# A change to a kernel

A Trainium2 kernel in raw Bass. Each change is traced through the code before it is run; then its result is given, and at the end why.

## The inputs

From the reference program:

~~~python
D_MODEL = 2048
BATCH = 1
SEQ = 256
DEPTH = 2
HEAD_DIM = 128
N_Q_HEADS = 8
N_KV_HEADS = 2
GQA_GROUP = N_Q_HEADS // N_KV_HEADS
N_MEM_HEADS = 4
MEM_TOKENS = 256
SGU_GROUPS = 4
SGU_CHUNK = 128
Q_BLOCK = 128
GRID_W = 64
ROPE_THETA = 10000.0
N_BRANCH = 3
EPS = 1e-6
D_FF = -(-8 * D_MODEL // (3 * 256)) * 256
SGU_WIDTH = SGU_GROUPS * HEAD_DIM
Q_WIDTH = N_Q_HEADS * HEAD_DIM
KV_WIDTH = N_KV_HEADS * HEAD_DIM
MEM_WIDTH = N_MEM_HEADS * HEAD_DIM
GATE_WIDTH = N_BRANCH * D_MODEL
IN_WIDTH = 2 * SGU_WIDTH + Q_WIDTH + 2 * KV_WIDTH + MEM_WIDTH + GATE_WIDTH
SPLIT_IDX = [2 * SGU_WIDTH,
             2 * SGU_WIDTH + Q_WIDTH,
             2 * SGU_WIDTH + Q_WIDTH + KV_WIDTH,
             2 * SGU_WIDTH + Q_WIDTH + 2 * KV_WIDTH,
             2 * SGU_WIDTH + Q_WIDTH + 2 * KV_WIDTH + MEM_WIDTH]
kernel_name = "hybrid_gated_sgu_gqa_memxattn_encoder"
_drawn_inputs = setup_inputs
def setup_inputs(seed: int = 0) -> dict:
    key = jax.random.key(seed)
    ks = jax.random.split(key, 24)
    f32 = jnp.float32
    def nrm(k, shape, fan_in):
        return jax.random.normal(k, shape, f32) * (fan_in ** -0.5)
    def gain(k, shape):
        return 1.0 + 0.05 * jax.random.normal(k, shape, f32)
    L = DEPTH
    return {
        "x": jax.random.normal(ks[0], (BATCH, SEQ, D_MODEL), f32),
        "mem": jax.random.normal(ks[1], (BATCH, MEM_TOKENS, D_MODEL), f32),
        "norm_mix": gain(ks[2], (L, D_MODEL)),
        "w_in": nrm(ks[3], (L, D_MODEL, IN_WIDTH), D_MODEL),
        "gate_b": 0.01 * jax.random.normal(ks[4], (L, N_BRANCH, D_MODEL), f32),
        "sgu_norm": gain(ks[5], (L, HEAD_DIM)),
        "sgu_w": nrm(ks[6], (L, SGU_GROUPS, SGU_CHUNK, SGU_CHUNK), SGU_CHUNK),
        "sgu_b": 1.0 + 0.05 * jax.random.normal(ks[7], (L, SGU_GROUPS, SGU_CHUNK), f32),
        "q_norm": gain(ks[8], (L, HEAD_DIM)),
        "k_norm": gain(ks[9], (L, HEAD_DIM)),
        "mem_norm": gain(ks[10], (L, D_MODEL)),
        "w_mem_kv": nrm(ks[11], (L, D_MODEL, 2 * MEM_WIDTH), D_MODEL),
        "mq_norm": gain(ks[12], (L, HEAD_DIM)),
        "mk_norm": gain(ks[13], (L, HEAD_DIM)),
        "w_br_sgu": nrm(ks[14], (L, SGU_WIDTH, D_MODEL), SGU_WIDTH),
        "w_br_attn": nrm(ks[15], (L, Q_WIDTH, D_MODEL), Q_WIDTH),
        "w_br_mem": nrm(ks[16], (L, MEM_WIDTH, D_MODEL), MEM_WIDTH),
        "w_out": nrm(ks[17], (L, D_MODEL, D_MODEL), D_MODEL),
        "norm_ffn": gain(ks[18], (L, D_MODEL)),
        "w_gate_up": nrm(ks[19], (L, D_MODEL, 2 * D_FF), D_MODEL),
        "w_down": nrm(ks[20], (L, D_FF, D_MODEL), D_FF),
    }
def setup_inputs(seed=0):
    import zlib
    import numpy as np
    out = dict(_drawn_inputs(seed))
    spreads = {}
    factors = {'gate_b': 8.0,
     'q_norm': 8.0,
     'k_norm': 8.0,
     'mem_norm': 8.0,
     'mq_norm': 8.0,
     'mk_norm': 8.0}
    for name, (base, spread) in spreads.items():
        noise = np.random.default_rng([zlib.crc32(name.encode()), seed]).standard_normal(out[name].shape)
        drawn = base * np.exp(spread * noise) if base else spread * noise
        out[name] = __import__('jax').numpy.asarray(drawn.astype(out[name].dtype))
    for name, factor in factors.items():
        out[name] = (out[name] * factor).astype(out[name].dtype)
    return out
~~~

## The kernel

This version passes the check below. Parts that the changes do not touch are left out, as marked.

~~~python
from contextlib import ExitStack
import numpy as np
import concourse.bass as bass
from concourse import mybir
F32 = mybir.dt.float32
F32R = mybir.dt.float32r
I32 = mybir.dt.int32
ALU = mybir.AluOpType
ACT = mybir.ActivationFunctionType
AX_X = mybir.AxisListType.X
P = 128
DEPTH = 2
D = 2048
SEQ = 256
TB = SEQ // P
HD = 128
# ... lines 17 to 20 left out
D_FF = 5632
# ... lines 22 to 26 left out
COLS = 512
KT = D // P
UNIT_KT = 4
HALF_KT = 2
UNIT = UNIT_KT * COLS
HALF = HALF_KT * COLS
NC = D // COLS
FULL = KT // HALF_KT
RAW_SLOTS = 4
DMA_RING = 2048
SPLIT_SLOTS = 4
ACT_GROUPS = D_FF // COLS
PART = 4
LAST = ACT_GROUPS - 2 * PART
SQ = 32
QUADS = P // SQ
MEMROW_UNIT, XT_UNIT, X_UNIT = RAW_SLOTS + 2, RAW_SLOTS + 3, 3 * RAW_SLOTS
TR_Y0 = 6 + NC
U_AT, U_OUT = 18, 38
# ... lines 46 to 51 stand in the diff
def units_of(w, chunk):
    k = w.shape[0] // (UNIT_KT * P)
    return (w[:, chunk * COLS:(chunk + 1) * COLS].reshape(k, UNIT_KT, P, COLS)
            .transpose(0, 2, 1, 3).reshape(k, P, UNIT))
def layer_stream(w_in, w_mem, w_sgu, w_attn, w_mbr, w_out, w_gu, w_down):
    z = [0, 1, 4, 5, 2, 3]
    g = [[(w_in, len(z) + NC * b + c) for c in range(NC)] for b in range(N_BRANCH)]
    order = [(w_mem, 0), (w_mem, 1)] + [(w_in, c) for c in z] + g[0] + [g[1][0]]
# ... lines 60 to 66 left out
    early, late = w_gu[:EARLY * COLS], w_gu[EARLY * COLS:]
    order += [(early, 0), (early, ACT_GROUPS), (late, 0), (late, ACT_GROUPS)]
    for j0, n in PARTS:
        for j in range(j0, j0 + n):
            if j > 0:
# ... lines 72 to 79 stand in the diff
            order += [(w_down[j0 * COLS:], c) for c in range(2, NC)]
# ... lines 81 to 86 stand in the diff
    for j_ in range(j0_, j0_ + n_):
        FFN_ORDER += [("b", j_)] + ([("a", j_ + 1)] if j_ + 1 < ACT_GROUPS else [])
    FFN_ORDER += [(p_, c_) for c_ in range(NC)]
FFN_ACC = {name: (2, 0, 1)[i % 3] for i, name in enumerate(FFN_ORDER)}
LAST_ACC = FFN_ACC[len(PARTS) - 1, NC - 1]
V_MEM, V_MIX, V_FFN, V_MQ, V_MK, V_SGUB = 0, KT, 2 * KT, 3 * KT, 3 * KT + 1, 3 * KT + 2
N_VEC = V_SGUB + SGU_G
HEADS_AT = 8 * FULL
POOL_FROM, POOL_TO = HEADS_AT + (NC + 1 + 9) * FULL, HEADS_AT + (NC + 1 + 9 + 2 + NC) * FULL + 12
BIAS_FREE = [HEADS_AT + FULL * c + 4 for c in range(1, NC + 1)]
# ... lines 97 to 107 stand in the diff
    def add(self, name, k=1):
        self.n[name] = self.n.get(name, 0) + k
    def at(self, name, more=0, times=1):
        return self.n.get(name, 0) * times + more
def trunk(nc, weights, x_in, xT_in, mem_in, memT_in, vecs_in, gains_in, sguT_in, rope_in, bias_in, out):
    with ExitStack() as ctx:
        def sb(name, shape, dt=F32):
            return ctx.enter_context(nc.sbuf_tensor(name, shape, dt))
        def psum(name, shape):
            return ctx.enter_context(nc.psum_tensor(name, shape, F32))
        def sem(name):
            return ctx.enter_context(nc.semaphore(name))
        raw = sb("raw", [P, RAW_SLOTS, UNIT])
        w_hi = sb("w_hi", [P, SPLIT_SLOTS, HALF], F32R)
        w_lo = sb("w_lo", [P, SPLIT_SLOTS, HALF], F32R)
        a_hi = sb("a_hi", [P, KT, SEQ], F32R)
        a_lo = sb("a_lo", [P, KT, SEQ], F32R)
        b_hi = sb("b_hi", [P, KT, SEQ], F32R)
        b_lo = sb("b_lo", [P, KT, SEQ], F32R)
# ... lines 127 to 140 stand in the diff
        stats = sb("stats", [P, 192])
# ... lines 142 to 147 stand in the diff
        uT = rows[:, R_V, :, :].rearrange("p t n -> p (t n)").rearrange("p (k s) -> p k s", k=SGU_G)
        yT = [rows[:, r, :, :].rearrange("p t n -> p (t n)").rearrange("p (k s) -> p k s", k=4)
              for r in (R_MQ, R_KV, R_Q, R_TMP)]
        v_rows = rows[:, R_KV, :, N_KV * HD:COLS]
# ... lines 152 to 161 left out
        den = stats[:, 84:88].rearrange("p (b t) -> p b t", t=TB)
        inv = stats[:, 88:92].rearrange("p (b t) -> p b t", t=TB)
        roles = [((a_hi, a_lo), (b_hi, b_lo)), ((b_hi, b_lo), (a_hi, a_lo))]
# ... lines 165 to 170 stand in the diff
        hi_ready, lo_ready, half_used = sem("hi_ready"), sem("lo_ready"), sem("half_used")
        pool_lo = sem("pool_lo")
        taken = [sem(f"taken{i}") for i in range(3)]
        tr_done, tr_free = sem("tr_done"), sem("tr_free")
        op_hi = sem("op_hi")
        heads_turned, u_turned = sem("heads_turned"), sem("u_turned")
        mem_ready, head_ready = sem("mem_ready"), sem("head_ready")
        rows_ready = sem("rows_ready")
        sig_ready = sem("sig_ready")
        sgu_done, sums_done, rs_ready = sem("sgu_done"), sem("sums_done"), sem("rs_ready")
        mem_loaded = [sem(f"mem_loaded{s}") for s in range(FULL)]
        second_loaded = [sem(f"second_loaded{s}") for s in range(RAW_SLOTS)]
        quarter_loaded, first_hi, first_ready = sem("quarter_loaded"), sem("first_hi"), sem("first_ready")
        first_op = sem("first_op")
        tail_ready = sem("tail_ready")
        y_turned, y_ready = sem("y_turned"), sem("y_ready")
        xT_loaded, h_ready = sem("xT_loaded"), sem("h_ready")
        x_loaded, memrow_loaded = sem("x_loaded"), sem("memrow_loaded")
        vecs_loaded, rope_loaded, layer_loaded = sem("vecs_loaded"), sem("rope_loaded"), sem("layer_loaded")
        bias_loaded, bias_used = [sem("bias_loaded0"), sem("bias_loaded1")], sem("bias_used")
        ident_ready = sem("ident_ready")
        scored, low_ready, exp_done = sem("scored"), sem("low_ready"), sem("exp_done")
        inv_ready, prob_ready = sem("inv_ready"), sem("prob_ready")
# ... lines 194 to 200 stand in the diff
            return m[:, TB * (a % 2):TB * (a % 2) + TB, :]
        def value_kt(a):
            return MEM_V_KT + a if a < N_MEM else KV_V_KT + (a - N_MEM) // GROUP
# ... lines 204 to 209 left out
        def columns(c):
            return slice(c * COLS, (c + 1) * COLS) if isinstance(c, int) else bass.ds(c * COLS, COLS)
# ... lines 212 to 215 left out
        def _(sp):
            stream = weights.rearrange("l u p n -> (l u) p n")
            def load_memory(s):
                kt = slice(s * HALF_KT, (s + 1) * HALF_KT)
# ... lines 220 to 226 stand in the diff
                sp.dma_start(raw[:, s, :], stream[u]).then_inc(raw_loaded[s], 16)
            sp.dma_start(raw[:, 0, 0:COLS], stream[0, :, 0:COLS]).then_inc(raw_loaded[0], 16)
            sp.dma_start(raw[:, 0, COLS:HALF], stream[0, :, COLS:HALF]).then_inc(quarter_loaded, 16)
            for s in range(RAW_SLOTS):
                if s > 0:
                    sp.dma_start(raw[:, s, 0:HALF], stream[s, :, 0:HALF]).then_inc(raw_loaded[s], 16)
                    load_memory(2 * s)
                sp.dma_start(raw[:, s, HALF:], stream[s, :, HALF:]).then_inc(second_loaded[s], 16)
# ... lines 235 to 250 left out
            for c in range(NC - 1):
                sp.wait_ge(x_final, c + 1)
                sp.dma_start(out_rows[:, :, columns(c)], x[:, :, columns(c)]).then_inc(stored, 16)
            sp.wait_ge(x_final, NC)
            sp.dma_start(out_rows[:, 0, columns(NC - 1)], x[:, 0, columns(NC - 1)]).then_inc(stored, 16)
            sp.wait_ge(x_final, NC + 1)
            sp.dma_start(out_rows[:, 1, D - COLS:D - COLS // 2], x[:, 1, D - COLS:D - COLS // 2]).then_inc(stored, 16)
            sp.wait_ge(stored, 16 * (NC - 1 + TB + 1))
        @block.gpsimd
        def _(pool):
# ... lines 261 to 277 left out
            def split_to(position):
                while n.n.get("half", 0) < position:
                    h = n.n.get("half", 0)
# ... lines 281 to 287 stand in the diff
            pool.wait_ge(half_used, FULL)
            pool.sem_inc(load_step, 1)
            pool.dma_start(rope[:, :, :, :], rope_in).then_inc(rope_loaded, 16)
            for layer in range(DEPTH):
                pool.wait_ge(scored, n.at("head", 1))
                pool.sem_inc(load_step, 1)
                pool.dma_start(sguT, sguT_in[layer]).then_inc(layer_loaded, 16)
# ... lines 295 to 301 stand in the diff
                    if a in (3, 7, 11):
                        load_bias(2 + a // 4, layer)
# ... lines 304 to 310 stand in the diff
            def half(acc_i, hi, lo, kt, first, last):
                at = n.at("half")
                slot = at % SPLIT_SLOTS
                for k in range(HALF_KT):
                    if at == 0 and k == 0:
                        pe.wait_ge(first_op, 1)
                        pe.wait_ge(first_ready, 1)
                    elif k == 0 and on_pool(at):
                        pe.wait_ge(pool_lo, pool_before(at + 1))
                    elif k == 0 or at == 0:
                        pe.wait_ge(lo_ready, at + 1 - pool_before(at + 1))
                    if at == 0 and k == 1:
                        pe.wait_ge(mem_ready, 1)
                    wh = w_hi[:, slot, k * COLS:(k + 1) * COLS]
                    wl = w_lo[:, slot, k * COLS:(k + 1) * COLS]
                    for t in range(TB):
                        o = acc[acc_i][:, t, :]
                        tok = slice(t * P, (t + 1) * P)
                        pe.matmul(o, hi[:, kt + k, tok], wh, start=first and k == 0, stop=False)
                        pe.matmul(o, hi[:, kt + k, tok], wl, start=False, stop=False)
                        mm = pe.matmul(o, lo[:, kt + k, tok], wh, start=False, stop=last and k == HALF_KT - 1)
                mm.then_inc(half_used, 1)
                n.add("half")
            def last_pair(acc_i, hi, lo, kt):
                at = n.at("half")
                for t in range(TB):
                    o = acc[acc_i][:, t, :]
                    tok = slice(t * P, (t + 1) * P)
                    for h in range(2):
                        if t == 0:
                            pe.wait_ge(lo_ready, at + h + 1 - pool_before(at + h + 1))
                        for k in range(HALF_KT):
                            wh = w_hi[:, (at + h) % SPLIT_SLOTS, columns(k)]
                            wl = w_lo[:, (at + h) % SPLIT_SLOTS, columns(k)]
                            row = kt + h * HALF_KT + k
                            pe.matmul(o, hi[:, row, tok], wh, start=False, stop=False)
                            pe.matmul(o, hi[:, row, tok], wl, start=False, stop=False)
                            mm = pe.matmul(o, lo[:, row, tok], wh, start=False, stop=h == 1 and k == HALF_KT - 1)
                    if t == 0:
# ... lines 350 to 355 stand in the diff
                    n.add(f"acc{acc_i}")
                for h in range(first, halves if upto is None else upto):
                    if h in need:
                        pe.wait_ge(tr_free, n.at("tr", 1 - need[h]))
                    half(acc_i, hi, lo, kt + h * HALF_KT, h == 0, h == halves - 1)
            def transposes(src, blocks=4):
                pe.wait_ge(tr_free, n.at("tr", 1))
# ... lines 363 to 376 left out
            def wait_taken(acc_i):
                pe.wait_ge(taken[acc_i], n.at(f"acc{acc_i}", 1))
            def head_scores(a):
                if a >= 2:
                    pe.wait_ge(exp_done, n.at("head", -1))
                for t in range(TB):
# ... lines 383 to 387 left out
                    mm = pe.matmul(scores[:, a % 2, t * SEQ:(t + 1) * SEQ], q_, k_, start=True, stop=True)
                mm.then_inc(scored, 1)
                n.add("head")
            def head_turn(a):
                pe.wait_ge(prob_ready, n.at("turned", 1))
                if a == 0:
                    pe.wait_ge(tr_free, n.at("tr", 1))
# ... lines 395 to 402 left out
            def head_values(a):
# ... lines 404 to 409 left out
                hi, lo = B
                for k in range(TB):
# ... lines 412 to 415 left out
                    mm = pe.matmul(o, v_hi, probT(lo, a)[:, k, :], start=False, stop=k == TB - 1)
                mm.then_inc(oT_done, 1)
# ... lines 418 to 422 left out
            for layer in range(DEPTH):
                A, B = roles[layer]
# ... lines 425 to 446 left out
                for g in range(SGU_G):
                    mm = pe.matmul(acc[2][:, g // 2, g % 2 * SEQ:(g % 2 + 1) * SEQ],
                                   sguT[:, g * P:(g + 1) * P], rows[:, R_V, :, g * HD:(g + 1) * HD],
                                   start=True, stop=True)
                mm.then_inc(sgu_done, 1)
# ... lines 452 to 495 left out
                first, second = FFN_ACC["a", 0], FFN_ACC["b", 0]
# ... lines 497 to 500 left out
                for p, (j0, groups) in enumerate(PARTS):
                    for j in range(j0, j0 + groups):
                        if j > 0:
                            chunk(FFN_ACC["b", j], *A)
                        n.add("tr")
                        if j + 1 < ACT_GROUPS:
# ... lines 507 to 515 stand in the diff
                        chunk(acc_of[1], *B, halves=halves, upto=halves - 2)
                        chunk(acc_of[0], *B, halves=halves, first=halves - 2, need={halves - 2: 0})
                        chunk(acc_of[1], *B, halves=halves, first=halves - 2)
                        for c in range(2, NC):
                            if layer < DEPTH - 1 or c < NC - 1:
# ... lines 521 to 525 left out
        def _(act):
            n = Counts()
            act.dma_start(vecs_all[:, :, :], vecs_in).then_inc(vecs_loaded, 16)
            for s in range(2):
                kt = slice(s * HALF_KT, (s + 1) * HALF_KT)
# ... lines 531 to 547 stand in the diff
                n.add("tr")
                act.wait_ge(tr_done, n.at("tr"))
            def op_gain(hi, kt0, gain):
                wait_tr()
# ... lines 552 to 566 left out
            def op_plain(hi):
                wait_tr()
                act.activation(hi, tr[:, :, :], ACT.Copy).then_inc(op_hi, 1)
            def turn_out(dst, scale=1.0, blocks=4):
                wait_tr()
                act.activation(dst, tr[:, 0:blocks, :], ACT.Copy, scale=scale).then_inc(tr_free, 1)
            def take_out(acc_i, r, func, sums=None, spare=None):
# ... lines 574 to 583 left out
                last.then_inc(taken[acc_i], 1)
                n.add(f"acc{acc_i}")
            def wait_taken(acc_i):
                n.add(f"acc{acc_i}")
                act.wait_ge(taken[acc_i], n.at(f"acc{acc_i}", 1))
# ... lines 589 to 599 left out
            def head_pT(a):
# ... lines 601 to 603 left out
                act.activation(probT(m_hi, a), pT_ps, ACT.Copy).then_inc(pT_hi, 1)
                n.add("pT")
            def head_out(a):
                act.wait_ge(oT_done, n.at("oT", 1))
                act.activation(m_hi[:, head_kt(a), :], oT_ps[:, a % 2, :], ACT.Copy).then_inc(op_hi, 1)
# ... lines 609 to 611 left out
            for layer in range(DEPTH):
                (h_hi, h_lo), (m_hi, m_lo) = roles[layer]
                if layer == 0:
                    act.wait_ge(ident_ready, 1)
                    act.activation(stats[:, 110:111], prob_b[:, 0, 0:1], ACT.Copy)
                    act.wait_ge(raw_loaded[0], 16)
                    act.activation(w_hi[:, 0, 0:COLS], raw[:, 0, 0:COLS], ACT.Copy).then_inc(first_hi, 1)
                    act.wait_ge(vecs_loaded, 16)
                    act.wait_ge(mem_loaded[0], 16)
                    for kt in range(HALF_KT):
                        act.activation(b_hi[:, kt, :], memT[:, kt, :], ACT.Copy,
                                       scale=vecs_all[:, 0, V_MEM + kt:V_MEM + kt + 1]).then_inc(op_hi, 1)
# ... lines 624 to 629 stand in the diff
                    split(4)
                    act.wait_ge(memrow_loaded, 16)
                    row_sums(mem_rows, 0, ss_mem)
# ... lines 633 to 721 left out
                def op_y(c):
                    act.wait_ge(y_turned, NC * layer + c + 1)
                    act.activation(m_hi[:, 4 * c:4 * c + 4, :], yT[c], ACT.Copy).then_inc(op_hi, 1)
# ... lines 725 to 754 left out
                def sigmoid_inner(j, ahead=4, behind=4):
                    split(ahead)
                    chunk_done(4)
                    for t in range(TB):
                        last = act.activation(rows[:, R_U, t, :], acc[FFN_ACC["a", j]][:, t, :], ACT.Sigmoid,
                                              scale=rs_ffn[:, t:t + 1])
                    last.then_inc(sig_ready, 1)
                    split(behind)
                split(8)
                act.wait_ge(rs_ready, n.at("layer", 2, 2))
                for p, (j0, groups) in enumerate(PARTS):
                    for j in range(j0, j0 + groups):
                        if j == 0:
                            sigmoid_inner(j, 0, 6)
                        else:
                            if j > j0:
                                sigmoid_inner(j)
                            else:
# ... lines 773 to 781 stand in the diff
                            if layer + 1 < DEPTH and k % 2 == 0:
                                op_mem(layer + 1, k // 2)
                for name in FFN_ORDER:
                    n.add(f"acc{FFN_ACC[name]}")
# ... lines 786 to 791 left out
        def _(dve):
            n = Counts()
            for s in (*taken, tr_free, scored):
                dve.sem_inc(s, 1)
# ... lines 796 to 809 stand in the diff
                n.add("op")
                dve.wait_ge(op_hi, n.at("op"))
            def op_gain(hi, lo, kt0, gain):
                wait_hi()
                for k in range(kt0, kt0 + 4):
                    last = dve.scalar_tensor_tensor(out=lo[:, k, :], in0=tr[:, k - kt0, :],
                                                    scalar=vecs_all[:, layer, gain + k:gain + k + 1],
                                                    in1=hi[:, k, :].bitcast(F32), op0=ALU.mult, op1=ALU.subtract)
                last.then_inc(tr_free, 1)
            def op_first(kt0):
                wait_hi()
                for k in range(kt0, kt0 + 4):
                    last = dve.scalar_tensor_tensor(out=a_lo[:, k, :], in0=xT[:, k, :],
# ... lines 823 to 825 left out
            def op_mem(of, s):
                wait_hi()
                hi, lo = roles[of][1]
                for kt in range(s * HALF_KT, (s + 1) * HALF_KT):
                    last = dve.scalar_tensor_tensor(out=lo[:, kt, :], in0=memT[:, kt, :],
# ... lines 831 to 835 left out
            def x_of(c):
                return x[:, :, columns(c)]
# ... lines 838 to 843 left out
            def turn(of, part):
                if part == 0:
                    dve.drain()
                    dve.wait_ge(tr_free, n.at("tr", 1))
# ... lines 848 to 854 left out
            def op_plain(kt):
                wait_hi()
                dve.tensor_tensor(m_lo[:, kt, :], tr[:, :, :], m_hi[:, kt, :].bitcast(F32), ALU.subtract
                                  ).then_inc(tr_free, 1)
            def rsqrt(out_, sums, width, times=None):
# ... lines 860 to 862 left out
                dve.drain()
                dve.tensor_scalar(b.bitcast(I32), v.bitcast(I32), 1, None, ALU.logical_shift_right)
                dve.drain()
                dve.tensor_scalar(g.bitcast(I32), b.bitcast(I32), -1.0, SEED, ALU.mult, ALU.add)
                for _ in range(3):
                    dve.drain()
                    dve.scalar_tensor_tensor(out=b, in0=g, scalar=-0.5, in1=g, op0=ALU.mult, op1=ALU.mult)
                    dve.drain()
                    dve.tensor_tensor(b, b, v, ALU.mult)
                    dve.drain()
                    last = dve.scalar_tensor_tensor(out=g, in0=b, scalar=1.5, in1=g, op0=ALU.add, op1=ALU.mult)
                if times is not None:
                    dve.drain()
# ... lines 876 to 879 left out
            def head_sums(r, tmp, heads=4):
                dve.tensor_tensor(by_head(tmp, heads), by_head(r, heads), by_head(r, heads), ALU.mult)
                dve.drain()
                dve.tensor_reduce(ss[:, 0:TB * heads].rearrange("p (t h) -> p t h", h=heads), by_head(tmp, heads),
                                  AX_X, ALU.add)
                dve.drain()
# ... lines 886 to 889 left out
            def rotate(r, tmp, tmp2, which, heads, blocks=range(TB)):
# ... lines 891 to 902 left out
                dve.drain()
                for t in blocks:
                    last = dve.tensor_tensor(rows[:, r, t, 0:heads * HD], rows[:, tmp, t, 0:heads * HD],
                                             rows[:, tmp2, t, 0:heads * HD], ALU.add)
                return last
            def rotate_block(r, spare, which, heads, t):
# ... lines 909 to 918 left out
                dve.drain()
                dve.tensor_tensor(rows[:, r, t, 0:heads * HD], rows[:, spare, 0, 0:heads * HD],
                                  rows[:, spare, 1, 0:heads * HD], ALU.add)
            def take_scaled(acc_i, dst, factor):
# ... lines 923 to 925 left out
                last.then_inc(taken[acc_i], 1)
                n.add(f"acc{acc_i}")
            def take_gate(acc_i, dst, k, lead=4):
                chunk_done(lead)
                dve.wait_ge(bias_loaded[k % 2], n.at(f"bias{k % 2}", 16, 16))
                for t in range(TB):
                    last = dve.scalar_tensor_tensor(out=dst[:, t, :], in0=acc[acc_i][:, t, :],
                                                    scalar=rs_x[:, t:t + 1], in1=bias[:, k % 2, :],
                                                    op0=ALU.mult, op1=ALU.add)
                last.then_inc(taken[acc_i], 1)
                dve.drain().then_inc(bias_used, 1)
                n.add(f"acc{acc_i}")
                n.add(f"bias{k % 2}")
            def take_x(acc_i, c):
                xc = x[:, :, columns(c)]
                last = dve.tensor_tensor(xc, acc[acc_i][:, :, :], xc, ALU.add)
                n.add(f"acc{acc_i}")
                return last
            def wait_taken(acc_i):
                n.add(f"acc{acc_i}")
                dve.wait_ge(taken[acc_i], n.at(f"acc{acc_i}", 1))
            def head_max(a):
# ... lines 948 to 950 left out
                dve.drain()
# ... lines 952 to 960 left out
            def values_lo(kt0, heads, src):
                n.add("v")
                dve.wait_ge(v_hi_ready, n.at("v"))
                dve.tensor_tensor(by_token(m_lo, kt0, heads), by_value_head(src),
                                  by_token(m_hi, kt0, heads).bitcast(F32), ALU.subtract).then_inc(v_ready, 1)
# ... lines 966 to 969 left out
            def head_out(a):
                wait_hi()
                dve.tensor_tensor(m_lo[:, head_kt(a), :], oT_ps[:, a % 2, :], m_hi[:, head_kt(a), :].bitcast(F32),
                                  ALU.subtract).then_inc(head_ready, 1)
# ... lines 974 to 986 left out
            for layer in range(DEPTH):
                (h_hi, h_lo), (m_hi, m_lo) = roles[layer]
                if layer == 0:
                    dve.wait_ge(first_hi, 1)
                    dve.tensor_tensor(w_lo[:, 0, 0:COLS], raw[:, 0, 0:COLS], w_hi[:, 0, 0:COLS].bitcast(F32),
                                      ALU.subtract).then_inc(first_ready, 1)
                    dve.wait_ge(vecs_loaded, 16)
                    for kt, done in ((0, first_op), (1, mem_ready)):
                        wait_hi()
                        dve.scalar_tensor_tensor(out=b_lo[:, kt, :], in0=memT[:, kt, :],
                                                 scalar=vecs_all[:, 0, V_MEM + kt:V_MEM + kt + 1],
                                                 in1=b_hi[:, kt, :].bitcast(F32), op0=ALU.mult,
                                                 op1=ALU.subtract).then_inc(done, 1)
                    dve.wait_ge(hi_ready, 1)
# ... lines 1001 to 1006 stand in the diff
                    split(6)
                    n.add("sums")
                    dve.wait_ge(sums_done, n.at("sums"))
# ... lines 1010 to 1022 left out
                    dve.drain()
# ... lines 1024 to 1026 left out
                else:
                    split(4)
                    chunk_done()
                    take_x(LAST_ACC, NC - 1).then_inc(taken[LAST_ACC], 1)
# ... lines 1031 to 1061 left out
                dve.drain()
# ... lines 1063 to 1087 left out
                dve.drain()
                split(1)
                for t in range(TB):
                    for g in range(SGU_G):
                        v_ = rows[:, R_V, t, g * HD:(g + 1) * HD]
                        last = dve.scalar_tensor_tensor(out=v_, in0=v_, scalar=rs[:, 4 * t + g:4 * t + g + 1],
# ... lines 1094 to 1098 left out
                for g in range(SGU_G):
                    u_ = rows[:, R_U, :, g * HD:(g + 1) * HD]
                    sp_ = acc[2][:, g // 2, g % 2 * SEQ:(g % 2 + 1) * SEQ].rearrange("p (t d) -> p t d", t=TB)
                    last = dve.scalar_tensor_tensor(out=u_, in0=sp_, scalar=vecs_all[:, layer, V_SGUB + g:V_SGUB + g + 1],
# ... lines 1103 to 1183 left out
                def op_y(c):
                    wait_hi()
                    dve.tensor_tensor(m_lo[:, 4 * c:4 * c + 4, :], yT[c], m_hi[:, 4 * c:4 * c + 4, :].bitcast(F32),
                                      ALU.subtract).then_inc(y_ready, 1)
                def gates(c):
# ... lines 1189 to 1198 left out
                    dve.tensor_tensor(yc, yc, acc[0][:, :, :], ALU.mult).then_inc(taken[0], 1)
                    n.add("acc0")
                def branch(acc_i, r, c):
                    yc = y_rows[:, :, columns(c)]
                    dve.tensor_tensor(rows[:, r, :, :], rows[:, r, :, :], acc[acc_i][:, :, :], ALU.mult
                                      ).then_inc(taken[acc_i], 1)
                    n.add(f"acc{acc_i}")
                    dve.drain()
                    return dve.tensor_tensor(yc, yc, rows[:, r, :, :], ALU.add)
                for c in range(NC - 1):
# ... lines 1209 to 1215 left out
                    dve.drain()
# ... lines 1217 to 1228 left out
                dve.drain()
# ... lines 1230 to 1236 left out
                take_x(X_ACC[0], 0).then_inc(taken[X_ACC[0]], 1)
# ... lines 1238 to 1241 left out
                take_x(X_ACC[1], 1).then_inc(taken[X_ACC[1]], 1)
# ... lines 1243 to 1250 left out
                for c in range(2, NC):
                    chunk_done()
                    take_x(X_ACC[c], c).then_inc(taken[X_ACC[c]], 1)
# ... lines 1254 to 1262 left out
                dve.drain()
                rsqrt(rs_ffn, ss_sum, D).then_inc(rs_ready, 1)
                def take_inner(acc_i, r):
                    for t in range(TB):
                        last = dve.scalar_tensor_tensor(out=rows[:, r, t, :], in0=acc[acc_i][:, t, :],
                                                        scalar=rs_ffn[:, t:t + 1], in1=rows[:, R_U, t, :],
                                                        op0=ALU.mult, op1=ALU.mult)
                    last.then_inc(taken[acc_i], 1)
                    n.add(f"acc{acc_i}")
                def gate_inner(j, ahead=5, behind=3):
                    split(ahead)
                    wait_sig()
                    take_inner(FFN_ACC["a", j], R_U)
                    split(behind)
                def add_x(p, c, before, after):
                    split(before)
                    chunk_done()
                    i = FFN_ACC[p, c]
                    take_x(i, c).then_inc(taken[i], 1)
# ... lines 1282 to 1287 stand in the diff
                            gate_inner(j, 8, 0)
                            dve.drain()
                            split(1)
                        else:
                            if j > j0:
                                gate_inner(j)
                            else:
                                add_x(p - 1, NC - 1, 4, 4)
                            split(4)
                        chunk_done()
                        take_inner(FFN_ACC["b", j], R_MQ)
# ... lines 1299 to 1309 stand in the diff
                            if layer + 1 < DEPTH and k % 2 == 1:
                                op_mem(layer + 1, k // 2)
                            if k in (5, 7, 13):
                                add_x(p, (5, 7, 13).index(k), 0, 0)
# ... lines 1314 to 1318 left out
            dve.tensor_tensor(xc[:, 0, :], acc[LAST_ACC][:, 0, :], xc[:, 0, :], ALU.add).then_inc(x_final, 1)
# ... lines 1320 to 1324 left out
def rope_tables():
    half = HD // 2
# ... lines 1327 to 1343 left out
        at = 0
# ... lines 1345 to 1374 left out
~~~

## The check

Each version is built for the chip and then run in the instruction-level simulator with its race detector on. The run must end, and the outputs must be finite and agree with the reference within bounds. A version can fail by a data race, a semaphore race, a deadlock, NaN or inf, wrong values, a read of memory that it has not written, or a refusal by the build. The simulator fills memory that was never written with NaN and refuses most reads of bytes that still belong to an earlier tile.

## Change 1, to the kernel above

~~~diff
--- before.py
+++ after.py
@@ -46,6 +46,10 @@
 MEM_V_KT, KV_V_KT = 10, 14
 PARTS = ((0, PART), (PART, PART), (2 * PART, LAST))
 EARLY = NC - 1
+PAIR_ORDER = ((0, 1), (0, 2), (1, 1), (0, 0), (1, 0), (0, 3), (1, 2), (1, 3))
+SEVEN_AT = PAIR_ORDER.index((0, 0))
+SEVEN = 7
+EXTRA = SEVEN - 4
 X_ACC = (0, 1, 2, 0)
 WARM_UP = 5
 SEED = float(0x5F3759DF)
@@ -72,8 +76,9 @@
                 order.append(b[j])
             if j + 1 < ACT_GROUPS:
                 order.append(a[j + 1])
-        if j0 + n < ACT_GROUPS:
-            order += [(w_down[j0 * COLS:(j0 + n) * COLS], c) for c in range(NC)]
+        if n == PART:
+            for c0 in range(0, NC, 2):
+                order += [(w_down[(j0 + g) * COLS:(j0 + g + 1) * COLS], c0 + c) for c, g in PAIR_ORDER]
         else:
             early, late = w_down[j0 * COLS:(j0 + n - 1) * COLS], w_down[(j0 + n - 1) * COLS:]
             order += [(early, 0), (early, 1), (late, 0), (late, 1)]
@@ -81,6 +86,14 @@
     return order
 N_UNITS = (2 * KT + 6 * KT + 3 * NC * KT + NC * (4 + 4 + 8) + NC * KT + 2 * ACT_GROUPS * KT
            + NC * D_FF // P) // UNIT_KT
+SEVEN_UNITS = []
+u_ = N_UNITS - (2 * ACT_GROUPS * KT + NC * D_FF // P) // UNIT_KT + 2 * KT // UNIT_KT
+for j0_, n_ in PARTS:
+    u_ += (2 * n_ - (j0_ == 0) - (j0_ + n_ == ACT_GROUPS)) * KT // UNIT_KT
+    if n_ == PART:
+        SEVEN_UNITS += [u_ + SEVEN_AT, u_ + 2 * PART + SEVEN_AT]
+    u_ += NC * n_
+LAYER_HALVES = 2 * N_UNITS + EXTRA * len(SEVEN_UNITS)
 MEM_UNIT = N_UNITS - 3 * NC * PART
 FFN_ORDER = [("a", 0)]
 for p_, (j0_, n_) in enumerate(PARTS):
@@ -97,11 +110,15 @@
 for c_ in range(NC - 1):
     BIAS_FREE += [HEADS_AT + FULL * (5 + 3 * c_) + 4, HEADS_AT + FULL * (5 + 3 * c_) + 11]
 def on_pool(h):
-    r = h % (2 * N_UNITS)
+    r = h % LAYER_HALVES
     return r % 4 == 0 and POOL_FROM <= r < POOL_TO
-POOL_HALVES = [h for h in range(DEPTH * 2 * N_UNITS) if on_pool(h)]
+POOL_HALVES = [h for h in range(DEPTH * LAYER_HALVES) if on_pool(h)]
 def pool_before(h):
     return sum(1 for p_ in POOL_HALVES if p_ < h)
+def halves_done(u):
+    layer, r = divmod(u, N_UNITS)
+    r += r in SEVEN_UNITS
+    return layer * LAYER_HALVES + 2 * (r + 1) + EXTRA * sum(1 for s_ in SEVEN_UNITS if s_ < r)
 class Counts:
     def __init__(self):
         self.n = {}
@@ -127,14 +144,14 @@
         x = sb("x", [P, TB, D])
         y = sb("y", [P, TB * D])
         rows = sb("rows", [P, 6, TB, COLS])
-        mem_v = sb("mem_v", [P, TB, COLS])
+        s_hi = sb("s_hi", [P, 4, HALF_KT, P], F32R)
+        s_lo = sb("s_lo", [P, 4, HALF_KT, P], F32R)
         mem_kT = sb("mem_kT", [P, N_MEM, SEQ])
         mem_qT = sb("mem_qT", [P, N_MEM, SEQ])
         kT = sb("kT", [P, N_KV, SEQ])
         qT = sb("qT", [P, N_Q, SEQ])
         prob_b = sb("prob_b", [P, TB, SEQ])
         rope = sb("rope", [P, 2, TB, HD])
-        turns = sb("turn", [P, 4, TB, HD])
         vecs_all = sb("vecs_all", [P, DEPTH, N_VEC])
         ident = sb("ident", [P, P])
         bias = sb("bias", [P, 2, COLS])
@@ -142,6 +159,12 @@
         R_U, R_V, R_KV, R_MQ, R_Q = 0, 1, 2, 3, 4
         R_MK, R_TMP = R_Q, R_Q + 1
         y_rows = y[:, :].rearrange("p (t n) -> p t n", t=TB)
+        mem_v = y_rows[:, :, 2 * COLS:3 * COLS]
+        turns = y_rows[:, :, 3 * COLS:4 * COLS].rearrange("p t (i d) -> p i t d", i=4)
+        a_raw = mem_qT[:, :, :]
+        upper_sums = mem_qT[:, :, :].rearrange("p i s -> p (i s)").rearrange("p (t n) -> p t n", t=TB)
+        lower_sums = mem_kT[:, :, :].rearrange("p i s -> p (i s)").rearrange("p (t n) -> p t n", t=TB)
+        s_raw = mem_kT[:, :, :].rearrange("p i (k t) -> p i k t", k=HALF_KT)
         xT = x[:, :, :].rearrange("p t d -> p (t d)").rearrange("p (k s) -> p k s", k=KT)
         memT = y[:, :].rearrange("p (k s) -> p k s", k=KT)
         mem_rows = rows[:, 0:4, :, :].rearrange("p a t n -> p (a t n)").rearrange("p (t n) -> p t n", t=TB)
@@ -165,6 +188,7 @@
         acc = [psum(f"acc{i}", [P, TB, COLS]) for i in range(3)]
         tr = psum("tr", [P, 4, SEQ])
         scores = acc[2]
+        tr_banks = tr[:, :, :].rearrange("p k s -> p (k s)").rearrange("p (b n) -> p b n", b=2)
         pT_ps = tr[:, 0:2, :]
         oT_ps = tr[:, 2:4, :]
         raw_loaded = [sem(f"raw_loaded{s}") for s in range(RAW_SLOTS)]
@@ -194,7 +218,11 @@
         pT_done, pT_hi, pT_ready, oT_done = sem("pT_done"), sem("pT_hi"), sem("pT_ready"), sem("oT_done")
         v_hi_ready, v_ready, u_ready = sem("v_hi_ready"), sem("v_ready"), sem("u_ready")
         stored, x_final = sem("stored"), sem("x_final")
+        t_ready, a_copied, s_sums = sem("t_ready"), sem("a_copied"), sem("s_sums")
+        s_hi_ready, s_ready, first_copied = sem("s_hi_ready"), sem("s_ready"), sem("first_copied")
         load_step = sem("load_step")
+        def raw_half(r):
+            return raw[:, r // 2 % RAW_SLOTS, r % 2 * HALF:(r % 2 + 1) * HALF]
         def prob(a):
             return rows[:, R_Q, :, 0:SEQ] if a % 2 == 0 else prob_b[:, :, :]
         def probT(m, a):
@@ -220,7 +248,7 @@
                 sp.dma_start(memT[:, kt, :], memT_in[:, kt, :]).then_inc(mem_loaded[s], 16)
             def load_unit(u):
                 s = u % RAW_SLOTS
-                freed = 2 * (u - RAW_SLOTS) + 2
+                freed = halves_done(u - RAW_SLOTS)
                 sp.wait_ge(lo_ready, freed - pool_before(freed))
                 if on_pool(freed - 2):
                     sp.wait_ge(pool_lo, pool_before(freed))
@@ -281,7 +309,7 @@
                     if on_pool(h):
                         pool.wait_ge(hi_ready, h + 1)
                         pool.tensor_tensor(w_lo[:, h % SPLIT_SLOTS, :],
-                                           raw[:, h // 2 % RAW_SLOTS, h % 2 * HALF:(h % 2 + 1) * HALF],
+                                           raw_half(h - h // LAYER_HALVES * (LAYER_HALVES - 2 * N_UNITS)),
                                            w_hi[:, h % SPLIT_SLOTS, :].bitcast(F32), ALU.subtract
                                            ).then_inc(pool_lo, 1)
                     n.add("half")
@@ -295,7 +323,7 @@
                 pool.dma_start(gains, gains_in[layer].to_broadcast([P, 3 * HD])).then_inc(layer_loaded, 16)
                 load_bias(0, layer)
                 load_bias(1, layer)
-                at = layer * 2 * N_UNITS
+                at = layer * LAYER_HALVES
                 for a in range(N_HEADS):
                     split_to(at + HEADS_AT + 2 * a + 10)
                     scale_head(a)
@@ -304,7 +332,7 @@
                 for k in range(5, N_BRANCH * NC):
                     split_to(at + BIAS_FREE[k - 2] + 1)
                     load_bias(k, layer)
-                split_to(at + 2 * N_UNITS)
+                split_to(at + LAYER_HALVES)
         @block.tensor
         def _(pe):
             n = Counts()
@@ -350,6 +378,39 @@
                         mm.then_inc(tail_ready, 1)
                 mm.then_inc(half_used, 2)
                 n.add("half", 2)
+            def group(acc_i, hi, lo, g, first=False, last=False):
+                if first:
+                    pe.wait_ge(taken[acc_i], n.at(f"acc{acc_i}", 1))
+                    n.add(f"acc{acc_i}")
+                half(acc_i, hi, lo, 4 * g, first, False)
+                half(acc_i, hi, lo, 4 * g + HALF_KT, False, last)
+            def product(o, hi, lo, first=False):
+                at = n.at("half")
+                slot = at % SPLIT_SLOTS
+                pe.wait_ge(lo_ready, at + 1 - pool_before(at + 1))
+                for k in range(HALF_KT):
+                    wh, wl = w_hi[:, slot, columns(k)], w_lo[:, slot, columns(k)]
+                    pe.matmul(o, hi[:, k, :], wh, start=first and k == 0, stop=False)
+                    pe.matmul(o, hi[:, k, :], wl, start=False, stop=False)
+                    mm = pe.matmul(o, lo[:, k, :], wh, start=False, stop=first and k == HALF_KT - 1)
+                mm.then_inc(half_used, 1)
+                n.add("half")
+            def seven_products(left, right, spare, hi, lo):
+                pe.wait_ge(taken[spare], n.at(f"acc{spare}", 1))
+                n.add(f"acc{spare}")
+                pe.wait_ge(tr_free, n.at("tr", 1))
+                n.add("tr")
+                n.add("seven")
+                pe.wait_ge(s_ready, (n.at("seven") + 1) // 2)
+                upper, lower = slice(0, HALF_KT), slice(HALF_KT, 2 * HALF_KT)
+                t0, t1 = slice(0, P), slice(P, 2 * P)
+                product(tr_banks[:, 0, :], hi[:, upper, t0], lo[:, upper, t0], True)
+                product(acc[left][:, 0, :], hi[:, lower, t0], lo[:, lower, t0])
+                product(acc[right][:, 0, :], s_hi[:, 3, :, :], s_lo[:, 3, :, :])
+                product(tr_banks[:, 1, :], s_hi[:, 2, :, :], s_lo[:, 2, :, :], True)
+                product(acc[spare][:, 1, :], s_hi[:, 0, :, :], s_lo[:, 0, :, :], True)
+                product(acc[spare][:, 0, :], s_hi[:, 1, :, :], s_lo[:, 1, :, :], True)
+                product(acc[left][:, 1, :], hi[:, lower, t1], lo[:, lower, t1])
             def chunk(acc_i, hi, lo, halves=FULL, kt=0, first=0, upto=None, need=()):
                 if first == 0:
                     pe.wait_ge(taken[acc_i], n.at(f"acc{acc_i}", 1))
@@ -507,9 +568,16 @@
                             chunk(FFN_ACC["a", j + 1], *A)
                     acc_of = [FFN_ACC[p, c] for c in range(NC)]
                     if groups == PART:
-                        chunk(acc_of[0], *B, need={0: 1, 6: 0})
-                        for c in range(1, NC):
-                            chunk(acc_of[c], *B)
+                        pe.wait_ge(tr_free, n.at("tr"))
+                        for c in range(0, NC, 2):
+                            left, right = acc_of[c], acc_of[c + 1]
+                            group(left, *B, 1, first=True)
+                            group(left, *B, 2)
+                            group(right, *B, 1, first=True)
+                            seven_products(left, right, 3 - left - right, *B)
+                            group(left, *B, 3, last=True)
+                            group(right, *B, 2)
+                            group(right, *B, 3, last=True)
                     else:
                         halves = 2 * groups
                         chunk(acc_of[0], *B, halves=halves, upto=halves - 2, need={0: 1})
@@ -531,17 +599,33 @@
                 act.dma_start(memT[:, kt, :], memT_in[:, kt, :]).then_inc(mem_loaded[s], 16)
             def split(halves):
                 for _ in range(halves):
-                    h = n.n.get("half", 0)
-                    slot, part = h // 2 % RAW_SLOTS, h % 2
-                    if part == 0:
-                        act.wait_ge(raw_loaded[slot], 16 * (h // (2 * RAW_SLOTS) + 1))
-                    elif h < 2 * RAW_SLOTS:
-                        act.wait_ge(second_loaded[slot], 16)
+                    h, r = n.at("half"), n.at("raw")
+                    if r % 2 == 0:
+                        wait_raw(r)
+                    elif r < 2 * RAW_SLOTS:
+                        act.wait_ge(second_loaded[r // 2 % RAW_SLOTS], 16)
                     if h >= SPLIT_SLOTS:
                         act.wait_ge(half_used, h - SPLIT_SLOTS + 1)
-                    act.activation(w_hi[:, h % SPLIT_SLOTS, :], raw[:, slot, part * HALF:(part + 1) * HALF],
-                                   ACT.Copy).then_inc(hi_ready, 1)
+                    act.activation(w_hi[:, h % SPLIT_SLOTS, :], raw_half(r), ACT.Copy).then_inc(hi_ready, 1)
                     n.add("half")
+                    n.add("raw")
+            def wait_raw(r):
+                act.wait_ge(raw_loaded[r // 2 % RAW_SLOTS], 16 * (r // (2 * RAW_SLOTS) + 1))
+            def split_seven():
+                r = n.at("raw")
+                wait_raw(r)
+                wait_raw(r + 2)
+                for i, part in enumerate((0, 1, 3, 3, 2, 0, 1)):
+                    h = n.at("half")
+                    act.wait_ge(half_used, h - SPLIT_SLOTS + 1)
+                    if i >= 3:
+                        n.add("t")
+                        act.wait_ge(t_ready, n.at("t"))
+                    act.activation(w_hi[:, h % SPLIT_SLOTS, :], raw_half(r + part), ACT.Copy).then_inc(hi_ready, 1)
+                    n.add("half")
+                n.add("raw", 4)
+                act.wait_ge(half_used, n.at("half", 1 - SEVEN))
+                act.activation(upper_sums[:, 0, :], tr_banks[:, 0, :], ACT.Copy).then_inc(first_copied, 1)
             def chunk_done(lead):
                 act.wait_ge(half_used, n.at("half", -lead))
             def wait_tr():
@@ -624,6 +708,7 @@
                     act.wait_ge(quarter_loaded, 16)
                     act.activation(w_hi[:, 0, COLS:HALF], raw[:, 0, COLS:HALF], ACT.Copy).then_inc(hi_ready, 1)
                     n.add("half")
+                    n.add("raw")
                     for s in range(1, FULL):
                         split(1)
                         op_mem(0, s)
@@ -773,9 +858,19 @@
                                 split(FULL)
                             split(FULL)
                         op_plain(m_hi[:, kts(j - j0), :])
+                        if j == j0 and groups == PART:
+                            act.activation(a_raw, tr[:, :, :], ACT.Copy).then_inc(a_copied, 1)
+                            n.add("s")
+                            act.wait_ge(s_sums, n.at("s"))
+                            act.activation(s_hi[:, :, :, :], s_raw, ACT.Copy).then_inc(s_hi_ready, 1)
                     if groups == PART:
-                        sigmoid_inner(j0 + groups)
-                        split((NC - 1) * FULL)
+                        sigmoid_inner(j0 + groups, 4, 2)
+                        split_seven()
+                        split(12)
+                        split_seven()
+                        split(6)
+                        n.add(f"acc{FFN_ACC[p, 2]}")
+                        n.add(f"acc{FFN_ACC[p, 1]}")
                     else:
                         for k in range(2 * groups * NC - FULL):
                             split(1)
@@ -796,14 +891,30 @@
             dve.sem_inc(bias_used, 2)
             def split(halves):
                 for _ in range(halves):
-                    h = n.n.get("half", 0)
-                    slot, part = h // 2 % RAW_SLOTS, h % 2
                     dve.wait_ge(hi_ready, n.at("half", 1))
-                    if not on_pool(h):
-                        dve.tensor_tensor(w_lo[:, h % SPLIT_SLOTS, :], raw[:, slot, part * HALF:(part + 1) * HALF],
-                                          w_hi[:, h % SPLIT_SLOTS, :].bitcast(F32), ALU.subtract
-                                          ).then_inc(lo_ready, 1)
+                    if not on_pool(n.at("half")):
+                        low_part(n.at("raw"))
                     n.add("half")
+                    n.add("raw")
+            def low_part(r):
+                slot = n.at("half") % SPLIT_SLOTS
+                dve.tensor_tensor(w_lo[:, slot, :], raw_half(r), w_hi[:, slot, :].bitcast(F32), ALU.subtract
+                                  ).then_inc(lo_ready, 1)
+            def split_seven():
+                r = n.at("raw")
+                b11, b21, b12, b22 = [raw_half(r + i) for i in range(4)]
+                for i, part in enumerate((0, 1, 3, 3, 2, 0, 1)):
+                    dve.wait_ge(hi_ready, n.at("half", 1))
+                    low_part(r + part)
+                    n.add("half")
+                    if i == 2:
+                        dve.tensor_tensor(b22, b22, b12, ALU.subtract).then_inc(t_ready, 1)
+                        dve.tensor_tensor(b12, b12, b11, ALU.subtract).then_inc(t_ready, 1)
+                        dve.drain()
+                        dve.tensor_tensor(b11, b22, b11, ALU.add).then_inc(t_ready, 1)
+                    if i == 3:
+                        dve.tensor_tensor(b21, b21, b11, ALU.subtract).then_inc(t_ready, 1)
+                n.add("raw", 4)
             def chunk_done(lead=4):
                 dve.wait_ge(half_used, n.at("half", -lead))
             def wait_hi():
@@ -1001,6 +1112,7 @@
                     dve.tensor_tensor(w_lo[:, 0, COLS:HALF], raw[:, 0, COLS:HALF], w_hi[:, 0, COLS:HALF].bitcast(F32),
                                       ALU.subtract).then_inc(lo_ready, 1)
                     n.add("half")
+                    n.add("raw")
                     for s in range(1, FULL):
                         split(1)
                         op_mem(0, s)
@@ -1282,6 +1394,47 @@
                     if layer == DEPTH - 1 and p == len(PARTS) - 1:
                         dve.drain().then_inc(x_final, 1)
                     split(after)
+                def seven_operands():
+                    a11, a12 = a_raw[:, 0:HALF_KT, 0:P], a_raw[:, HALF_KT:, 0:P]
+                    a21, a22 = a_raw[:, 0:HALF_KT, P:], a_raw[:, HALF_KT:, P:]
+                    dve.wait_ge(a_copied, n.at("s", 1))
+                    dve.tensor_tensor(s_raw[:, 0, :, :], a21, a22, ALU.add)
+                    dve.tensor_tensor(s_raw[:, 2, :, :], a11, a21, ALU.subtract)
+                    dve.drain()
+                    dve.tensor_tensor(s_raw[:, 1, :, :], s_raw[:, 0, :, :], a11, ALU.subtract)
+                    dve.drain()
+                    dve.tensor_tensor(s_raw[:, 3, :, :], a12, s_raw[:, 1, :, :], ALU.subtract).then_inc(s_sums, 1)
+                def seven_operands_lo():
+                    n.add("s")
+                    dve.wait_ge(s_hi_ready, n.at("s"))
+                    dve.tensor_tensor(s_lo[:, :, :, :], s_raw, s_hi[:, :, :, :].bitcast(F32), ALU.subtract
+                                      ).then_inc(s_ready, 1)
+                def down_pair(p, c):
+                    left, right = FFN_ACC[p, c], FFN_ACC[p, c + 1]
+                    spare = 3 - left - right
+                    p7, p6, p5 = tr_banks[:, 1, :], acc[spare][:, 0, :], acc[spare][:, 1, :]
+                    at = n.at("half")
+                    split_seven()
+                    split(2)
+                    dve.wait_ge(half_used, at + SEVEN - 1)
+                    n.add("copied")
+                    dve.wait_ge(first_copied, n.at("copied"))
+                    dve.tensor_tensor(lower_sums[:, 0, :], p6, upper_sums[:, 0, :], ALU.add)
+                    dve.drain()
+                    dve.tensor_tensor(upper_sums[:, 1, :], p7, lower_sums[:, 0, :], ALU.add).then_inc(tr_free, 1)
+                    n.add("tr")
+                    split(1)
+                    dve.drain()
+                    dve.tensor_tensor(lower_sums[:, 1, :], p5, upper_sums[:, 1, :], ALU.add)
+                    dve.tensor_tensor(lower_sums[:, 0, :], p5, lower_sums[:, 0, :], ALU.add).then_inc(taken[spare], 1)
+                    n.add(f"acc{spare}")
+                    split(1)
+                    dve.tensor_tensor(x_of(c), upper_sums, x_of(c), ALU.add)
+                    split(1)
+                    dve.drain()
+                    dve.tensor_tensor(x_of(c + 1), lower_sums, x_of(c + 1), ALU.add)
+                    split(1)
+                    add_x(p, c, 0, 0)
                 for p, (j0, groups) in enumerate(PARTS):
                     for j in range(j0, j0 + groups):
                         if j == 0:
@@ -1299,11 +1452,16 @@
                         for part in range(QUADS):
                             turn(rows_of(R_MQ), part)
                             split(1)
+                        if j == j0 and groups == PART:
+                            seven_operands()
                         op_plain(kts(j - j0))
+                        if j == j0 and groups == PART:
+                            seven_operands_lo()
                     if groups == PART:
-                        gate_inner(j0 + groups)
-                        for c in range(NC - 1):
-                            add_x(p, c, 4, 4)
+                        gate_inner(j0 + groups, 5, 1)
+                        down_pair(p, 0)
+                        add_x(p, 1, 4, 2)
+                        down_pair(p, 2)
                     else:
                         for k in range(2 * groups * NC - FULL):
                             split(1)
~~~

### Trace

1. Hunks in diff order.
- Constants: `PAIR_ORDER`, `SEVEN_AT`=3, `SEVEN`=7, `EXTRA`=3.
- Stream: `w_down` units of the 4-group parts are reordered by column pair.
- `SEVEN_UNITS`, `LAYER_HALVES`, `on_pool`, `halves_done`: half counts and weight-unit counts now differ.
- Buffers: `s_hi`, `s_lo` added; `mem_v`, `turns` moved into `y`; `a_raw`/`upper_sums` on `mem_qT`; `s_raw`/`lower_sums` on `mem_kT`; `tr_banks` on `tr`.
- Semaphores: `t_ready`, `a_copied`, `s_sums`, `s_hi_ready`, `s_ready`, `first_copied`.
- SP and Pool: refill count, `raw_half`, layer bases.
- PE: `group`, `product`, `seven_products`, new down loop.
- ACT: separate "raw" count, `split_seven`, operand copies, new split totals.
- DVE: `low_part`, `split_seven`, `seven_operands`, `down_pair`, new schedule.

2. Is the algebra right? `s_raw` 0..3 hold S1=a21+a22, S2=S1-a11, S3=a11-a21, S4=a12-S2. DVE turns b22 into T3=b22-b12, b12 into T1=b12-b11, b11 into T2=T3+b11, and b21 into b21-T2=-T4. Parts `(0, 1, 3, 3, 2, 0, 1)` give B11, B21, B22, T3, T1, T2, -T4. The products are P1 in tr bank 0, P2 in left[0], P3 in right[0], P7 in tr bank 1, P5 in spare[1], P6 in spare[0], -P4 in left[1]. `lower_sums[0]` becomes U2=P1+P6 and then U2+P5; `upper_sums[1]`=U2+P7; `lower_sums[1]`=U2+P7+P5. Adding the accumulators gives all four Winograd quadrants, so the formula is right.

3. Unit counts. N_UNITS = 976/4 = 244. `u_` starts at 244-132+8 = 120; part 0 adds 28, giving 148 and seven-units 151 and 159. Part 1 adds 16+32, giving 196 and units 199 and 207. The tail is 212+20+12 = 244. LAYER_HALVES = 488+12 = 500, a multiple of 4. POOL_TO = 64+160+12 = 236 lies before the first seven, so Pool's `raw_half` shift by layer is enough.

4. Can SP refill raw too early? For unit 151, `r += 1` and the count includes 151: freed = 2*153+3 = 309. The halves before unit 151 are 302, so 302+7 = 309 is the whole seven. Unit 152 gives the same value. Unit 153 gives 311. `lo_ready` at that value follows every low part and every T write on DVE's queue.

5. Do the three engines agree on halves? PE's pair is 6+7+6 = 19. DVE does 5+1, seven, 2+1+1+1+1 = 6; then `add_x(p, 1, 4, 2)` supplies 6 for the second pair. ACT does 4+2, seven, 12, seven, 6. All three match. `down_pair` ends with `add_x(p, c, 0, 0)`, whose lag of 4 lands just after the left group 3.

6. Accumulators rotate 2,0,1. In the first pair the spare last held ("a", j0+4), freed in `gate_inner`. In the second pair it held (p,1), freed in `add_x(p, 1, 4, 2)` before `down_pair(p, 2)`. PE adds one acc count per spare, DVE adds one with `taken[spare]`, and ACT adds FFN_ACC[p,2] and FFN_ACC[p,1], which are those two spares.

7. `tr`: PE first waits `n.at("tr")`, which covers groups 0 to 2; `seven_products` then waits one more, which covers group 3 and an empty `tr`. Bank 0 is copied by ACT after `half_used` shows P1; DVE waits `first_copied` before releasing `tr`. P7 writes the other bank, so ACT's copy shares no bank with PE. P6, P7 and P5 are read after at+6 products. `start` is set for the four fresh banks, while P2, P3 and P4 add onto started groups. DVE operands hold at most one PSUM tensor each.

8. Could ACT and DVE block each other? ACT sends `op_hi`, then `a_copied`, then waits `s_sums`; DVE waits `a_copied`, sends `s_sums`, then runs `op_plain`, which needs the earlier `op_hi`. No cycle. ACT's fourth to seventh splits wait `t_ready` 1 to 4, sent by DVE after halves already delivered. `s_ready` is (1+1)//2 = 1 and (2+1)//2 = 1, then 2 for the next part.

9. Reuse of storage. `s_hi` and `s_lo` of part 1 are written after the second down pair's wait for six products, which includes every s product. The second `upper_sums[:, 0, :]` copy needs P1 of that pair, whose `lo_ready` follows DVE's earlier add of `upper_sums`. SBUF: +8192 bytes for s, -4096 -4096 for `mem_v` and `turns`, net zero. The readers of `mem_v` and `turns` stand in left-out lines, so their lifetime inside `y` cannot be checked.

10. DVE read-after-write on its own queue. In `down_pair`, `upper_sums[:, 1, :]` is written, then `split(1)`, `dve.drain()`, then read. `lower_sums` is drained too. `x_of(c + 1)` is written, one split follows, then four more, and `chunk_done` lag 4 covers that one split. These are ordered.

11. Same question for `split_seven`. At i=2: T3, T1, `dve.drain()`, then `tensor_tensor(b11, b22, b11, ALU.add)`, which writes T2. At i=3: `wait_ge(hi_ready, ...)`, `low_part(r + 3)`, then `tensor_tensor(b21, b21, b11, ALU.subtract)` reads T2. No drain lies between the T2 write and this read.

12. Does the `hi_ready` wait cover it? ACT's i=3 split waits only `t_ready` 1 of the group, which is T3, the first of three increments. It can be complete before T2 is written. T2 is the third increment, and only ACT's i=5 split waits for it. The `low_part` between neither waits for T2 nor reads b11. The first trip (half 302) and all later ones are alike.

13. Does one intervening instruction order the pair? The Trainium skill on VectorE says a same-engine read-after-write is not made safe by the pipe flush; it also reports that one intervening DVE op removed the stale read in measurement. That is an observation about values, not a semaphore order. This kernel puts `dve.drain()` even where a split intervenes: `gate_inner(j, 8, 0)`, `dve.drain()`, `split(1)`, and the drain after `split(1)` in `down_pair`. Here neither a drain nor a semaphore closes the pair.

14. Forecast: counts, algebra, banks and slots hold. The weak place is the T2 write of `b11` followed by the read for `b21`, with no drain and no wait that includes T2. A race detector that demands an explicit order should report it in the first seven; if an intervening op counts, the version should pass. A data race is the likelier first failure.

Verdict before the run: it fails with a data race (chance of passing: 45 in 100).

### Result

The version failed with a data race.

~~~text
RaceCondition: Single-core race (core 0)
READ(raw) without proper synchronization with prior op WRITE(raw) which is DVE instruction #915, but this READ is only synchronized with DVE instructions through #914.
Prior Instruction I-19346 : DVE TensorTensor out=[dt.float32@raw_set+6144:[[8192, 128], [1, 1024]]] in=[dt.float32@raw_set+1024:[[8192, 128], [1, 1024]], dt.float32@raw_set+6144:[[8192, 128], [1, 1024]]] op=AluOpType.add  update:S[t_ready]++1
Current Instruction I-19349 : DVE TensorTensor out=[dt.float32@raw_set+7168:[[8192, 128], [1, 1024]]] in=[dt.float32@raw_set+7168:[[8192, 128], [1, 1024]], dt.float32@raw_set+6144:[[8192, 128], [1, 1024]]] op=AluOpType.subtract  update:S[t_ready]++1
~~~

## Trying a fix

Step 11 found it: prior I-19346, DVE #915, writes T2 into `b11` (offset 6144); I-19349 reads it for `b21` (offset 7168). The read is ordered only through #914. It needs a drain directly before the `b21` subtraction, since `t_ready` reaches ACT too late.

~~~diff
--- before.py
+++ after.py
@@ -914,4 +914,5 @@
                         dve.tensor_tensor(b11, b22, b11, ALU.add).then_inc(t_ready, 1)
                     if i == 3:
+                        dve.drain()
                         dve.tensor_tensor(b21, b21, b11, ALU.subtract).then_inc(t_ready, 1)
                 n.add("raw", 4)
~~~

The drain follows the T2 write on the same queue, so the read of `b11` is ordered in all four seven-product groups. It changes no semaphore count, buffer or split total and waits for no other engine. The printed sums in `down_pair` and `seven_operands` already have drains or round trips. The remaining risk is a hidden fault later, likely where `mem_v` or `turns` shares `y` with `memT` in left-out lines. Chance of passing: 79 in 100.

The patched version passed the check.

The pass confirms that the drain orders the T2 write before the `b21` read and that no later fault stood behind it in this check; it was not run on a chip. The patch cures the fault and gives up no part of the change. "all four seven-product groups" is short: `SEVEN_UNITS` holds four per layer, so eight over `DEPTH` = 2. The forecast's worry about `mem_v` and `turns` guessed at left-out lines.

## Why change 1 failed

The race detector's message gives the deciding rule: DVE queue order plus an intervening op is not synchronisation. Before the change, the DVE `split` only read `raw` and wrote `w_lo`, so no such pair existed there.

Harm on a chip is unclear: the measurement named in step 13, in which one intervening DVE op removed the stale read, was of other cases, though `low_part` intervenes here.

The trace in hindsight. Steps 11 and 12 decided it. In step 12, "only ACT's i=5 split waits for it" is too narrow: the i=6 split waits for the fourth `t_ready` increment, a count that also includes T2; both come too late for this read.

The open doubt in step 13, whether an intervening op counts, is settled for the checker: it does not. The lifetime of `mem_v` and `turns` inside `y` (step 9) rested on left-out lines; the patched version keeps that layout, so this check raises nothing there. The trace named no second fault, and the run showed none.

To carry over. When a VectorE instruction reads bytes that an earlier VectorE instruction wrote, look between the two for a drain, or for a wait that can be met only after the write has completed; a wait on an earlier increment and another op in between do not satisfy the race detector.
